# A change to a kernel

A Trainium2 kernel in Tile. Each change is traced through the code before it is run; then its result is given, and at the end why.

## The reference

~~~python
import numpy as np
def setup_inputs():
    n_experts, capacity, hidden, expert_hidden = 8, 256, 512, 2048
    return {
        "x": np.random.randn(n_experts, capacity, hidden).astype(np.float32),
        "w1": np.random.randn(n_experts, hidden, expert_hidden).astype(np.float32),
        "w2": np.random.randn(n_experts, expert_hidden, hidden).astype(np.float32),
        "b1": np.random.randn(n_experts, expert_hidden).astype(np.float32),
        "b2": np.random.randn(n_experts, hidden).astype(np.float32),
    }
def reference(x: np.ndarray, w1: np.ndarray, w2: np.ndarray,
              b1: np.ndarray, b2: np.ndarray) -> np.ndarray:
    h = np.matmul(x, w1) + b1[:, np.newaxis, :]
    h = np.maximum(h, 0)
    return (np.matmul(h, w2) + b2[:, np.newaxis, :]).astype(np.float32)
import numpy as _np_drawn
_drawn = setup_inputs
def setup_inputs():
    _np_drawn.random.seed(5911908)
    return _drawn()
~~~

## The kernel

This version passes the check below.

~~~python
from contextlib import ExitStack
import concourse.bass as bass
import concourse.tile as tile
from concourse import bass_utils, mybir
from concourse._compat import with_exitstack
@with_exitstack
def kernel_body(
    ctx: ExitStack,
    tc: tile.TileContext,
    x: bass.AP,
    w1: bass.AP,
    w2: bass.AP,
    b1: bass.AP,
    b2: bass.AP,
    out: bass.AP,
):
    nc = tc.nc
    fp32 = mybir.dt.float32
    fp16 = mybir.dt.float16
    relu_of = mybir.ActivationFunctionType.Relu
    E, T, H = x.shape
    M = w1.shape[2]
    P = 128
    nTB = T // P
    nKC = H // P
    nJ = M // P
    B = 32
    nB = P // B
    LAG = 3
    NW = 3
    NX = 4
    NH = LAG + 1
    NPH = 4
    GROUPS = {0: 4, 4: 2}
    GROUP_OF = {f + i: (f, n) for f, n in GROUPS.items() for i in range(n)}
    FIRST = {0: 1, 1: 1, 2: 2, 4: 4}
    X_OF = {f + i: (f, n, i) for f, n in FIRST.items() for i in range(n)}
    HALVED = (E - 2, E - 1)
    CUT = nJ // 2
    nQ = 2
    QJ = nJ // nQ
    ENDS = nTB * nQ
    def sb(name, shape, dt=fp16):
        return nc.alloc_sbuf_tensor(name, shape, dt).ap()
    w1_f = sb("w1sb", [P, NW * nKC * M + nJ])
    w1_sb = w1_f[:, 0 : NW * nKC * M].rearrange("p (n kc m) -> p n kc m", n=NW, kc=nKC)
    w2_sb = sb("w2sb", [P, NW, nJ, H])
    hT = sb("hTsb", [P, NH, nJ, T])
    xT = sb("xTsb", [P, NX, nKC, T])
    x16 = {f: sb(f"x16_{f}", [P, n * nTB, H]) for f, n in FIRST.items()}
    grouped = {f: sb(f"outg{f}", [P, n * nTB, H], fp32) for f, n in GROUPS.items()}
    pair = [sb(f"pair{i}", [P, nTB, H], fp32) for i in range(2)]
    b2_sb = sb("b2sb", [1, E * H])
    b1_rows = sb("b1rows", [E * nB, M // nB], fp32)
    b1T = sb("b1T", [P, nJ * B + nB - 1], fp32)
    ident = sb("ident", [P, P])
    ones1 = sb("ones1", [1, P])
    steps = hT[:, NH - 1, 0 : B * B // T, :].rearrange("p a (n c) -> p (a n) c", c=B)
    steps_turned = hT[:, NH - 1, B * B // T : 2 * B * B // T, :].rearrange(
        "p a (n c) -> p (a n) c", c=B)
    ph = [nc.alloc_psum_tensor(f"ph{i}", [P, 512], fp32).ap() for i in range(NPH)]
    po = nc.alloc_psum_tensor("po", [P, 2, nTB, 512], fp32).ap()
    def sem(name):
        return nc.alloc_semaphore(name)
    s_xg = {f: sem(f"s_xg{f}") for f in FIRST}
    s_w1 = [sem(f"s_w1_{e}") for e in range(E)]
    s_w2 = {(e, h): sem(f"s_w2_{e}_{h}") for e in range(E) for h in range(2 if e in HALVED else 1)}
    s_b1 = sem("s_b1")
    s_b2 = sem("s_b2")
    s_out = {e: sem(f"s_out{e}") for e in (0, 4, E - 2)}
    memsets = sem("memsets")
    turned_steps = sem("turned_steps")
    made_ident = sem("made_ident")
    cast = sem("cast")
    halves = sem("halves")
    pt_full = sem("pt_full")
    xT_full = sem("xT_full")
    b1T_full = sem("b1T_full")
    w1_in = sem("w1_in")
    w2_in = sem("w2_in")
    ph_full = sem("ph_full")
    ph_free = sem("ph_free")
    po_full = sem("po_full")
    po_free_a = sem("po_free_a")
    po_free_d = sem("po_free_d")
    def rows_of(e):
        return P // GROUP_OF[e][1] if e in GROUP_OF else P
    def x_rows(e):
        return FIRST[X_OF[e][0]] * nTB
    def relu(e, j):
        rows = rows_of(e)
        R = x_rows(e)
        to, columns = hT[:, e % NH, j, :], ph[j % NPH][:, 0:T]
        if T // rows > R:
            m = T // rows // R
            to = to.rearrange("p (m r i) -> p m r i", m=m, r=R)
            columns = columns.rearrange("p (r i m) -> p m r i", r=R, m=m)
        else:
            m = R // (T // rows)
            to = to.rearrange("p (r i m) -> p r i m", m=m, i=rows // m)
            columns = columns.rearrange("p (m r i) -> p r i m", m=m, i=rows // m)
        at = j * B + e * nB + nB - 1
        return nc.scalar.activation(
            out=to, in_=columns, func=relu_of, bias=b1T[:, at : at + 1], scale=1.0)
    def result(e):
        if e in GROUP_OF:
            first, n = GROUP_OF[e]
            return grouped[first], (e - first) * (P // n), P // n, n
        return pair[e - (E - 2)], 0, P, 1
    def evict(e, tb, k, copy):
        t, at, rows, split = result(e)
        return copy(
            out=t[at : at + rows, tb * split + k, :],
            in_=po[k * rows : (k + 1) * rows, e % 2, tb, 0:H])
    def pieces(e, tb, on_scalar):
        split = result(e)[3]
        lo = min(2, split) if e == 0 and tb == 0 else (split if tb else 0)
        return range(0, lo) if on_scalar else range(lo, split)
    def out_of(first, n):
        return out[first : first + n].rearrange("e (p r) h -> (e p) r h", r=n * nTB)
    x32 = {e: pair[e] for e in range(2)}
    x32[2] = grouped[0][:, 0 : FIRST[2] * nTB, :]
    def x_of(first):
        n = FIRST[first]
        return x[first : first + n].rearrange("e (p r) h -> (e p) r h", r=n * nTB)
    def run_sync():
        s = nc.sync
        for first in (0, 1, 2):
            s.dma_start(out=x32[first], in_=x_of(first)).then_inc(s_xg[first], 16)
            if first == 1:
                s.dma_start(
                    out=b1_rows, in_=b1.rearrange("e (b i) -> (e b) i", b=nB)).then_inc(s_b1, 16)
        for step in range(E + LAG):
            if step < E:
                s.wait_ge(s_w1[step], 16)
                s.sem_inc(w1_in, 1)
            if step >= LAG:
                e = step - LAG
                for h in range(2):
                    if (e, h) in s_w2:
                        s.wait_ge(s_w2[e, h], 16)
                    s.sem_inc(w2_in, nQ // 2)
                    if e == E - 1 and h == 0:
                        s.wait_ge(po_free_a, E)
                        s.wait_ge(po_free_d, E)
                        s.dma_start(out=out_of(E - 2, 1), in_=pair[0]).then_inc(s_out[E - 2], 16)
    def run_gpsimd():
        g = nc.gpsimd
        def load_w1(e):
            if e >= NW:
                g.wait_ge(ph_full, nJ * (e - NW + 1))
            g.dma_start(
                out=w1_sb[:, e % NW], in_=w1[e].rearrange("(p kc) m -> p kc m", kc=nKC)
            ).then_inc(s_w1[e], 16)
        def load_w2(e):
            if e >= NW:
                g.wait_ge(po_full, ENDS * (e - NW + 1))
            src = w2[e].rearrange("(p j) h -> p j h", j=nJ)
            cuts = (0, CUT, nJ) if e in HALVED else (0, nJ)
            for h, (lo, hi) in enumerate(zip(cuts, cuts[1:])):
                g.dma_start(
                    out=w2_sb[:, e % NW, lo:hi], in_=src[:, lo:hi]).then_inc(s_w2[e, h], 16)
        load_w1(0)
        g.dma_start(
            out=b2_sb, in_=b2.rearrange("e h -> (e h)").rearrange("(o f) -> o f", o=1)
        ).then_inc(s_b2, 16)
        g.memset(steps, 0.0).then_inc(memsets, 1)
        g.memset(ident, 0.0).then_inc(memsets, 1)
        g.memset(ones1, 1.0).then_inc(memsets, 1)
        g.wait_ge(memsets, 1)
        g.memset(steps.rearrange("p n c -> p (n c)")[:, :: B + 1], 1.0).then_inc(memsets, 1)
        for step in range(1, E + LAG):
            if step < E:
                if step == 4:
                    g.dma_start(out=x16[step], in_=x_of(step)).then_inc(s_xg[step], 16)
                load_w1(step)
            if step >= LAG:
                load_w2(step - LAG)
        g.wait_ge(s_w2[E - 1, 0], 16)
        for first in sorted(GROUPS, reverse=True):
            done = 1 + first + GROUPS[first]
            g.wait_ge(po_free_a, done)
            g.wait_ge(po_free_d, done)
            g.dma_start(out=out_of(first, GROUPS[first]), in_=grouped[first]).then_inc(
                s_out[first], 16)
    def run_scalar():
        a = nc.scalar
        a.sem_inc(ph_free, NPH)
        a.sem_inc(po_free_a, 1)
        a.wait_ge(turned_steps, 1)
        a.wait_ge(memsets, 4)
        for b in range(nB):
            part = slice(b * B, (b + 1) * B)
            ins = a.copy(out=ident[part, part], in_=steps_turned[part, :, 0])
        ins.then_inc(made_ident, 1)
        a.wait_ge(s_xg[2], 16)
        a.copy(out=x16[2], in_=x32[2]).then_inc(cast, 1)
        a.wait_ge(b1T_full, 1)
        for step in range(E + LAG):
            if step < E:
                for j in range(nJ):
                    a.wait_ge(ph_full, nJ * step + j + 1)
                    if j == 0 and step >= NH:
                        a.wait_ge(po_full, ENDS * (step - NH + 1))
                    relu(step, j).then_inc(ph_free, 1)
            if step >= LAG:
                e = step - LAG
                todo = [(tb, k) for tb in range(nTB) for k in pieces(e, tb, True)]
                for n, (tb, k) in enumerate(todo):
                    a.wait_ge(po_full, ENDS * (e + 1) - 1 + tb)
                    if e == E - 1 or e == E - 2:
                        a.wait_ge(halves, 2)
                    ins = evict(e, tb, k, a.copy)
                ins.then_inc(po_free_a, 1)
    def run_vector():
        v = nc.vector
        v.sem_inc(po_free_d, 1)
        v.wait_ge(memsets, 4)
        v.transpose(out=steps_turned, in_=steps).then_inc(turned_steps, 1)
        for e in range(2):
            v.wait_ge(s_xg[e], 16)
            v.tensor_copy(out=x16[e], in_=x32[e]).then_inc(halves, 1)
        for e in range(2):
            v.wait_ge(pt_full, e + 1)
            v.tensor_copy(
                out=xT[:, e],
                in_=ph[2 + e].bitcast(fp16).rearrange("p (kc t) -> p kc t", kc=nKC),
            ).then_inc(xT_full, 1)
        v.wait_ge(s_b1, 16)
        for b in range(nB):
            ins = v.transpose(
                out=b1T[b * B : (b + 1) * B, nB - 1 - b : nB - 1 - b + nJ * B],
                in_=b1_rows.rearrange("r (i j) -> r j i", j=nJ))
        ins.then_inc(b1T_full, 1)
        def turn(e):
            first, n, at = X_OF[e]
            R, wide = n * nTB, P // n
            if at == 0:
                v.wait_ge(*((cast, 1) if first == 2 else (s_xg[first], 16)))
            if e >= NX:
                v.wait_ge(ph_full, nJ * (e - NX + 1))
            to = xT[:, e % NX].rearrange("p kc (r i) -> p kc r i", r=R)
            for half in range(wide // B):
                p0 = at * wide + half * B
                for b in range(nB):
                    src = x16[first][p0 : p0 + B, :, b * (H // nB) : (b + 1) * (H // nB)]
                    ins = v.transpose(
                        out=to[b * B : (b + 1) * B, :, :, half * B : (half + 1) * B],
                        in_=src.rearrange("p r (i kc) -> p kc r i", kc=nKC))
            ins.then_inc(xT_full, 1)
        turn(2)
        turn(3)
        for e in range(E):
            if e + NX < E:
                turn(e + NX)
            todo = [(tb, k) for tb in range(nTB) for k in pieces(e, tb, False)]
            for tb, k in todo:
                v.wait_ge(po_full, ENDS * (e + 1) - 1 + tb)
                ins = evict(e, tb, k, v.tensor_copy)
            ins.then_inc(po_free_d, 1)
    def run_tensor():
        t = nc.tensor
        t.wait_ge(made_ident, 1)
        for e in range(2):
            t.wait_ge(halves, e + 1)
            pt = ph[2 + e].bitcast(fp16).rearrange("p (kc r i) -> p kc r i", kc=nKC, r=nTB)
            for r in range(nTB):
                rows = x16[e][:, r, :].rearrange("p (i kc) -> p kc i", kc=nKC)
                for kc in range(nKC):
                    ins = t.transpose(out=pt[:, kc, r, :], in_=rows[:, kc, :], identity=ident)
            ins.then_inc(pt_full, 1)
        t.wait_ge(xT_full, 2)
        t.wait_ge(memsets, 4)
        t.wait_ge(s_b2, 16)
        mult, mod, least = (getattr(mybir.AluOpType, n) for n in ("mult", "python_mod", "min"))
        xT_f = xT.rearrange("p n kc t -> p (n kc t)")
        w2_f = w2_sb.rearrange("p n j h -> p (n j h)")
        hT_f = hT.rearrange("p n j t -> p (n j t)")
        po_f = po.rearrange("p n tb h -> p (n tb h)")
        names = ("due", "w1_at", "x_at", "due2", "w2_at", "h_at", "o_at", "b_at", "next_e", "all_h", "next_s")
        due, w1_at, x_at, due2, w2_at, h_at, o_at, b_at, next_e, all_h, next_s = (
            t.alloc_register(n) for n in names)
        t.reg_mov(x_at, 0)
        for r in (w1_at, due2, w2_at, h_at, o_at, b_at, next_e):
            t.reg_add(r, x_at, 0)
        t.reg_add(due, x_at, 2)
        t.reg_add(next_s, x_at, 1)
        def val(r, top, low=0):
            return t.snap(r, min_val=low, max_val=top)
        def turn_over(r, by, size):
            t.reg_add(r, r, by)
            t.reg_alu(r, r, size, mod)
        def ahead(*aps, weights=False):
            t.keepalive_nop([t.lower_ap(ap, for_matmul_weights=weights) for ap in aps])
        def w1_cols(at, i, kc):
            return w1_f[:, bass.ds(at + (kc * M + i), M)].rearrange(
                "p (q j) -> p q j", j=nJ)[:, :, 0]
        with t.Fori(0, E + LAG) as s:
            with t.If(s < E):
                turn = val(next_s, E, 1)
                t.wait_ge(w1_in, turn)
                t.wait_ge(xT_full, turn)
                t.reg_add(next_s, next_s, 1)
                x_e = val(x_at, (NX - 1) * nKC * T)
                x_cols = [xT_f[:, bass.ds(x_e + kc * T, T)] for kc in range(nKC)]
                ahead(*x_cols[0:2])
                ahead(*x_cols[2:4])
                with t.Fori(0, nJ // NPH):
                    w1_j = val(w1_at, (NW - 1) * nKC * M + nJ - NPH)
                    for i in range(NPH):
                        if i % 2 == 0:
                            t.wait_ge(ph_free, val(due, E * nJ, 1))
                        for kc in range(nKC):
                            if kc % 2 == 0:
                                ahead(w1_cols(w1_j, i, kc), w1_cols(w1_j, i, kc + 1), weights=True)
                            if i % 2 == 1 and kc == nKC - 1:
                                t.reg_add(due, due, 2)
                            ins = t.matmul(
                                out=ph[i][:, 0:T],
                                lhsT=w1_cols(w1_j, i, kc),
                                rhs=x_cols[kc],
                                start=(kc == 0),
                                stop=(kc == nKC - 1),
                            )
                        ins.then_inc(ph_full, 1)
                    t.reg_add(w1_at, w1_at, NPH)
                turn_over(w1_at, nKC * M - nJ, NW * nKC * M)
                turn_over(x_at, nKC * T, NX * nKC * T)
            with t.If(s >= LAG):
                o = val(o_at, nTB * 512)
                b_e = val(b_at, (E - 1) * H)
                for tb in range(nTB):
                    t.matmul(
                        out=po_f[:, bass.ds(o + tb * 512, H)],
                        lhsT=ones1,
                        rhs=b2_sb[0:1, bass.ds(b_e, H)],
                        start=True,
                        stop=False,
                        skip_group_check=True,
                    )
                with t.Fori(0, nQ):
                    t.reg_add(due2, due2, 1)
                    t.wait_ge(w2_in, val(due2, nQ * E, 1))
                    w_e = val(w2_at, (NW * nJ - QJ) * H)
                    h_e = val(h_at, (NH * nJ - QJ) * T)
                    for tb in range(nTB):
                        for j in range(QJ):
                            ins = t.matmul(
                                out=po_f[:, bass.ds(o + tb * 512, H)],
                                lhsT=hT_f[:, bass.ds(h_e + (j * T + tb * P), P)],
                                rhs=w2_f[:, bass.ds(w_e + j * H, H)],
                                start=False,
                                stop=(j == QJ - 1),
                                skip_group_check=True,
                            )
                        ins.then_inc(po_full, 1)
                    turn_over(w2_at, QJ * H, NW * nJ * H)
                    turn_over(h_at, QJ * T, NH * nJ * T)
                turn_over(o_at, nTB * 512, 2 * nTB * 512)
                t.reg_add(b_at, b_at, H)
                t.reg_add(next_e, next_e, 1)
                t.reg_alu(all_h, next_e, nJ, mult)
                t.reg_add(all_h, all_h, nJ + NPH)
                t.reg_alu(all_h, all_h, E * nJ + NPH, least)
                done, turned = val(next_e, E, 1), val(all_h, E * nJ + NPH, 1)
                t.wait_ge(po_free_a, done)
                t.wait_ge(po_free_d, done)
                t.wait_ge(ph_free, turned)
    with tc.tile_critical(sync_engine=mybir.EngineType.SP, no_gpsimd_drain=True):
        run_gpsimd()
        run_sync()
        run_scalar()
        run_vector()
        run_tensor()
        nc.sync.wait_ge(po_free_a, 1 + E)
        nc.sync.wait_ge(po_free_d, 1 + E)
    last = tc.keep_in_program_order(nc.sync.dma_start(out=out_of(E - 1, 1), in_=pair[1]))
    with tc.issue_after(last.ins):
        landed = nc.sync.alloc_register("landed")
        nc.sync.reg_mov(landed, 16)
        whole = nc.sync.snap(landed, min_val=1, max_val=16)
        for done in s_out.values():
            nc.sync.wait_ge(done, whole)
        nc.sync.sem_inc(memsets, 1)
_INS = ['x', 'w1', 'w2', 'b1', 'b2']
_OUTS = [((8, 256, 512), 'float32')]
def kernel(**inputs):
    import numpy as _np
    import concourse.bacc as _bacc
    import concourse.tile as _tile
    from concourse import mybir as _mybir
    from concourse.bass_utils import run_bass_kernel_spmd as _run
    nc = _bacc.Bacc("TRN2", target_bir_lowering=False, num_devices=1)
    arrays, args = {}, []
    for name in _INS:
        a = _np.ascontiguousarray(inputs[name])
        if a.dtype.kind in "iu":
            a = a.astype(_np.int64)
        arrays[f"in_{name}_dram"] = a
        args.append(nc.dram_tensor(f"in_{name}_dram", a.shape, _mybir.dt.from_np(a.dtype), kind="ExternalInput").ap())
    for i, (shape, dtype) in enumerate(_OUTS):
        dt = _mybir.dt.from_np(_np.dtype(dtype))
        args.append(nc.dram_tensor(f"out_{i}_dram", shape, dt, kind="ExternalOutput").ap())
    with _tile.TileContext(nc) as tc:
        kernel_body(tc, *args)
    r = _run(nc, [arrays], core_ids=[0])
    got = tuple(r.results[0][f"out_{i}_dram"] for i in range(len(_OUTS)))
    return got[0]
~~~

## The check

Each version is built for the chip and then run in the instruction-level simulator with its race detector on. The run must end, and the outputs must be finite and agree with the reference within bounds. A version can fail by a data race, a semaphore race, a deadlock, NaN or inf, wrong values, a read of memory that it has not written, or a refusal by the build. The simulator fills memory that was never written with NaN and refuses most reads of bytes that still belong to an earlier tile. Tile gives a tile its slot at its first write; tiles of one tag take their slots in the order in which the code first writes them, while other ready work may be reordered; a deadlock over slots is found when the kernel is built.

## Change 1, to the kernel above

~~~diff
--- before.py
+++ after.py
@@ -62,17 +62,16 @@
     po = nc.alloc_psum_tensor("po", [P, 2, nTB, 512], fp32).ap()
     def sem(name):
         return nc.alloc_semaphore(name)
-    s_xg = {f: sem(f"s_xg{f}") for f in FIRST}
+    s_xg = {f: sem(f"s_xg{f}") for f in FIRST if f > 2}
     s_w1 = [sem(f"s_w1_{e}") for e in range(E)]
     s_w2 = {(e, h): sem(f"s_w2_{e}_{h}") for e in range(E) for h in range(2 if e in HALVED else 1)}
-    s_b1 = sem("s_b1")
     s_b2 = sem("s_b2")
     s_out = {e: sem(f"s_out{e}") for e in (0, 4, E - 2)}
     memsets = sem("memsets")
     turned_steps = sem("turned_steps")
     made_ident = sem("made_ident")
     cast = sem("cast")
-    halves = sem("halves")
+    cast2 = sem("cast2")
     pt_full = sem("pt_full")
     xT_full = sem("xT_full")
     b1T_full = sem("b1T_full")
@@ -125,11 +124,6 @@
         return x[first : first + n].rearrange("e (p r) h -> (e p) r h", r=n * nTB)
     def run_sync():
         s = nc.sync
-        for first in (0, 1, 2):
-            s.dma_start(out=x32[first], in_=x_of(first)).then_inc(s_xg[first], 16)
-            if first == 1:
-                s.dma_start(
-                    out=b1_rows, in_=b1.rearrange("e (b i) -> (e b) i", b=nB)).then_inc(s_b1, 16)
         for step in range(E + LAG):
             if step < E:
                 s.wait_ge(s_w1[step], 16)
@@ -171,9 +165,11 @@
         g.memset(steps.rearrange("p n c -> p (n c)")[:, :: B + 1], 1.0).then_inc(memsets, 1)
         for step in range(1, E + LAG):
             if step < E:
-                if step == 4:
+                if step in s_xg:
                     g.dma_start(out=x16[step], in_=x_of(step)).then_inc(s_xg[step], 16)
                 load_w1(step)
+            if step == 1:
+                tc.wait_critical_data_deps()
             if step >= LAG:
                 load_w2(step - LAG)
         g.wait_ge(s_w2[E - 1, 0], 16)
@@ -193,8 +189,7 @@
             part = slice(b * B, (b + 1) * B)
             ins = a.copy(out=ident[part, part], in_=steps_turned[part, :, 0])
         ins.then_inc(made_ident, 1)
-        a.wait_ge(s_xg[2], 16)
-        a.copy(out=x16[2], in_=x32[2]).then_inc(cast, 1)
+        a.copy(out=x16[2], in_=x32[2]).then_inc(cast2, 1)
         a.wait_ge(b1T_full, 1)
         for step in range(E + LAG):
             if step < E:
@@ -209,7 +204,7 @@
                 for n, (tb, k) in enumerate(todo):
                     a.wait_ge(po_full, ENDS * (e + 1) - 1 + tb)
                     if e == E - 1 or e == E - 2:
-                        a.wait_ge(halves, 2)
+                        a.wait_ge(cast, 2)
                     ins = evict(e, tb, k, a.copy)
                 ins.then_inc(po_free_a, 1)
     def run_vector():
@@ -218,15 +213,13 @@
         v.wait_ge(memsets, 4)
         v.transpose(out=steps_turned, in_=steps).then_inc(turned_steps, 1)
         for e in range(2):
-            v.wait_ge(s_xg[e], 16)
-            v.tensor_copy(out=x16[e], in_=x32[e]).then_inc(halves, 1)
+            v.tensor_copy(out=x16[e], in_=x32[e]).then_inc(cast, 1)
         for e in range(2):
             v.wait_ge(pt_full, e + 1)
             v.tensor_copy(
                 out=xT[:, e],
                 in_=ph[2 + e].bitcast(fp16).rearrange("p (kc t) -> p kc t", kc=nKC),
             ).then_inc(xT_full, 1)
-        v.wait_ge(s_b1, 16)
         for b in range(nB):
             ins = v.transpose(
                 out=b1T[b * B : (b + 1) * B, nB - 1 - b : nB - 1 - b + nJ * B],
@@ -236,7 +229,7 @@
             first, n, at = X_OF[e]
             R, wide = n * nTB, P // n
             if at == 0:
-                v.wait_ge(*((cast, 1) if first == 2 else (s_xg[first], 16)))
+                v.wait_ge(*((s_xg[first], 16) if first in s_xg else (cast2, 1)))
             if e >= NX:
                 v.wait_ge(ph_full, nJ * (e - NX + 1))
             to = xT[:, e % NX].rearrange("p kc (r i) -> p kc r i", r=R)
@@ -262,7 +255,7 @@
         t = nc.tensor
         t.wait_ge(made_ident, 1)
         for e in range(2):
-            t.wait_ge(halves, e + 1)
+            t.wait_ge(cast, e + 1)
             pt = ph[2 + e].bitcast(fp16).rearrange("p (kc r i) -> p kc r i", kc=nKC, r=nTB)
             for r in range(nTB):
                 rows = x16[e][:, r, :].rearrange("p (i kc) -> p kc i", kc=nKC)
@@ -366,7 +359,14 @@
                 t.wait_ge(po_free_a, done)
                 t.wait_ge(po_free_d, done)
                 t.wait_ge(ph_free, turned)
-    with tc.tile_critical(sync_engine=mybir.EngineType.SP, no_gpsimd_drain=True):
+    for to, rows in (
+        (x32[0], x_of(0)),
+        (x32[1], x_of(1)),
+        (b1_rows, b1.rearrange("e (b i) -> (e b) i", b=nB)),
+        (x32[2], x_of(2)),
+    ):
+        tc.keep_in_program_order(nc.sync.dma_start(out=to, in_=rows))
+    with tc.tile_critical(sync_engine=mybir.EngineType.Pool, no_gpsimd_drain=True):
         run_gpsimd()
         run_sync()
         run_scalar()
~~~

### Trace

1. Hunks in order.
- Semaphores: `s_xg` keeps only key 4; `s_b1` is removed; `halves` becomes `cast2`.
- `run_sync`: the loads of `x32[0]`, `x32[1]`, `b1_rows`, `x32[2]` leave the section, with their increments.
- `run_gpsimd`: `step == 4` becomes `step in s_xg`; `tc.wait_critical_data_deps()` is added after `load_w1(1)`.
- `run_scalar`: `a.wait_ge(s_xg[2], 16)` is removed; the copy increments `cast2`; the late wait is on `cast`, 2.
- `run_vector`: the waits on `s_xg[e]` and `s_b1` are removed; the two casts increment `cast`; `turn` waits on `cast2` or `s_xg[4]`.
- `run_tensor`: waits on `cast`, e + 1.
- Tail: the four loads are issued on `nc.sync` before `tile_critical`; `sync_engine` goes from SP to Pool.

2. Renamed semaphores. `cast` is incremented only by the two VectorE copies, reaching 1 and then 2. TensorE waits for 1 and 2, ScalarE waits for 2 at e = 6 and 7. This is the old `halves` count exactly. `cast2` has one increment, from `a.copy(out=x16[2], ...)`, and reaches 1. No line still names `halves` or `s_b1`, and `s_xg[0..2]` are no longer indexed. Each wait has a single source of increments.

3. `turn` and `step in s_xg`. `X_OF` gives 2 → (2, 2, 0), 3 → (2, 2, 1), 4 → (4, 4, 0), 5..7 → (4, 4, 1..3). `turn(2)` has at = 0 and first = 2, which is not in `s_xg`, so it waits on `cast2` ≥ 1. `turn(3)` has at = 1 and follows on the same queue. `turn(4)` waits on `s_xg[4]` ≥ 16. On Pool, `step in s_xg` holds for step 4 only. Both conditions select what they selected before.

4. The four moved loads. They write `pair[0]`, `pair[1]`, `b1_rows` and `grouped[0][:, 0:4, :]`, with unchanged shapes, dtype and queue, and no cast. They now carry no hand-written increment. Their readers inside the section are:
- VectorE `tensor_copy(out=x16[e], in_=x32[e])`, e = 0, 1;
- ScalarE `a.copy(out=x16[2], in_=x32[2])`;
- VectorE `transpose(... in_=b1_rows...)`, four times.
The Trainium skill, page "DMA: Bandwidth & Descriptors", states that the completion semaphore is the ordering a kernel has for a DMA's data. So some wait by Tile must stand between these loads and those readers.

5. Where that wait sits. Without the new call, the section is scheduled as one unit and would start after its inputs. The call `tc.wait_critical_data_deps()` is traced once, inside `run_gpsimd`, at step 1. Its body is not printed. Its name, its position in Pool's stream and `sync_engine=...Pool` indicate a wait on Pool's queue at that point for the outside loads. The question is whether each reader is ordered after that point by a printed line.

6. Pool's stream up to that point: `load_w1(0)`; the `b2_sb` DMA; memsets of `steps`, `ident`, `ones1` (`memsets` 1, 2, 3); `g.wait_ge(memsets, 1)`; the diagonal memset (`memsets` 4); `load_w1(1)`; then the call. All four of Pool's increments of `memsets` come before the call. After it Pool issues `load_w1(2)`, `load_w1(3)` behind `ph_full` ≥ 16, and `load_w2(0)`. The first increment produced behind the call is `s_w1[2]`.

7. VectorE's stream: `sem_inc(po_free_d, 1)`; `wait_ge(memsets, 4)`; the transpose into `steps_turned`; then at once `tensor_copy(out=x16[0], in_=x32[0])`. Does `memsets` ≥ 4 imply that `pair[0]` has landed? By step 6 the value 4 is reached before Pool arrives at the call, and no memset depends on an SP load. No printed wait covers `pair[0]`, and the same holds for `pair[1]` in the next copy. The load of `x32[0]` is 256 × 512 × 4 = 524,288 bytes and shares the DMA engines with the `w1[0]` load of 4 MiB source bytes.

8. ScalarE's stream: `turned_steps` ≥ 1, `memsets` ≥ 4, four copies into `ident`, then `a.copy(out=x16[2], in_=x32[2])`. Both waits trace back to the memsets only. `x32[2]` is the last of the four loads, 1 MiB, and the one wait that named it was removed. This read has no printed guard either.

9. `b1_rows`: the transposes follow `pt_full` ≥ 2, which follows `cast` ≥ 2 and `made_ident`. That chain passes through steps 7 and 8 and never through Pool's call. `s_b1` was the only link to this load, so this read is also open on the printed lines.

10. The other reading. The call may release every engine of the section: each of the other engines would be held at the section's entry until Pool passes the call, while Pool's earlier instructions run ahead. Is the code consistent with that? What Pool does before the call touches `w1_sb`, `b2_sb`, `steps`, `ident`, `ones1`, none of which the moved loads write. Pool itself never reads `x32` or `b1_rows` as inputs, so a wait that bound Pool alone would protect none of the four readers. `run_gpsimd()` is traced first, so the call precedes every traced instruction of the other engines. Naming Pool as `sync_engine` fits an engine that signals the rest. All three facts fit a call that gates the other engines. This corrects step 5: the indication there covers where the wait sits, not whom it releases. Under this reading steps 7 to 9 close at `tc.wait_critical_data_deps()`.

11. Deadlock under that reading. Pool's only wait before the call is `g.wait_ge(memsets, 1)`, met by its own memset. The SP loads are issued before the section and wait on nothing inside it. `a.sem_inc(ph_free, NPH)` and the `po_free` seeds come later but Pool needs `ph_full` only from step 3. No cycle forms.

12. Later writes to the same bytes. `grouped[0]` is overwritten by `evict(0, ...)`. ScalarE's pieces follow its own copy: its wait on `ph_full` at step 2 covers matmuls that waited for `xT_full` ≥ 3, which `turn(2)` raises after waiting on `cast2`. VectorE's pieces follow `turn(2)`, which waited on `cast2`. `pair[0]` and `pair[1]` are overwritten at e = 6, 7: ScalarE waits on `cast` ≥ 2, and VectorE, which made those reads itself, has waited on `pt_full` ≥ 2, which TensorE raises after its wait on `cast` ≥ 2. These guards match the old ones under new names.

13. Tail. The section still ends with SP waiting on `po_free_a` and `po_free_d` ≥ 9, then the `pair[1]` store and the waits on `s_out[0]`, `s_out[4]`, `s_out[6]` ≥ 16. Pool's stores of `grouped[4]` and `grouped[0]` are covered by those waits, independent of `sync_engine`. No allocation changes.

14. Weighing. Counts, legality, reuse and the tail close in steps 2, 3, 11, 12 and 13. The riskiest new access is VectorE's read of `x32[0]`, with ScalarE's read of `x32[2]` next. No hand-written semaphore orders them; what can is Tile's wait, at the section's entry or at `tc.wait_critical_data_deps()`. If it binds Pool alone and nothing holds VectorE at the section's entry, a data race on `pair[0]` is met first. The structure in step 10, where a Pool-only wait would serve no reader, favours a call that holds the other engines, so a pass is forecast, with the race as the main alternative.

Verdict before the run: it passes the check (chance of passing: 66 in 100).

### Result

The version passed the check.

## Why change 1 passed

A near version read memory that it had not written, or went out of bounds:

~~~text
RuntimeError: Attempt to read data for sbuf tensor pair0_59 (id: 21) accessed memory that's potentially conflicting with
  - pair0_60 (line 48, id: 22)
~~~

From that version to this one (the hunks that bear on the fault; 11 others are left out):

~~~diff
--- before.py
+++ after.py
@@ -43,8 +43,4 @@
     def sb(name, shape, dt=fp16):
         return nc.alloc_sbuf_tensor(name, shape, dt).ap()
-    def sb_twice(name, shape):
-        at = nc.sbuf_base
-        sb(f"{name}_room", shape, fp32)
-        return [nc.alloc_sbuf_tensor_at(name, shape, fp32, offset=at).ap() for _ in range(2)]
     w1_f = sb("w1sb", [P, NW * nKC * M + nJ])
     w1_sb = w1_f[:, 0 : NW * nKC * M].rearrange("p (n kc m) -> p n kc m", n=NW, kc=nKC)
@@ -53,8 +49,8 @@
     xT = sb("xTsb", [P, NX, nKC, T])
     x16 = {f: sb(f"x16_{f}", [P, n * nTB, H]) for f, n in FIRST.items()}
-    grouped = {f: sb_twice(f"outg{f}", [P, n * nTB, H]) for f, n in GROUPS.items()}
-    pair = [sb_twice(f"pair{i}", [P, nTB, H]) for i in range(2)]
+    grouped = {f: sb(f"outg{f}", [P, n * nTB, H], fp32) for f, n in GROUPS.items()}
+    pair = [sb(f"pair{i}", [P, nTB, H], fp32) for i in range(2)]
     b2_sb = sb("b2sb", [1, E * H])
-    b1_rows, b1_rows_early = sb_twice("b1rows", [E * nB, M // nB])
+    b1_rows = sb("b1rows", [E * nB, M // nB], fp32)
     b1T = sb("b1T", [P, nJ * B + nB - 1], fp32)
     ident = sb("ident", [P, P])
@@ -123,6 +118,6 @@
     def out_of(first, n):
         return out[first : first + n].rearrange("e (p r) h -> (e p) r h", r=n * nTB)
-    x32 = {e: pair[e][0] for e in range(2)}
-    x32[2] = grouped[0][0][:, 0 : FIRST[2] * nTB, :]
+    x32 = {e: pair[e] for e in range(2)}
+    x32[2] = grouped[0][:, 0 : FIRST[2] * nTB, :]
     def x_of(first):
         n = FIRST[first]
@@ -171,7 +166,9 @@
         for step in range(1, E + LAG):
             if step < E:
-                if step == 4:
+                if step in s_xg:
                     g.dma_start(out=x16[step], in_=x_of(step)).then_inc(s_xg[step], 16)
                 load_w1(step)
+            if step == 1:
+                tc.wait_critical_data_deps()
             if step >= LAG:
                 load_w2(step - LAG)
@@ -218,6 +214,5 @@
         v.transpose(out=steps_turned, in_=steps).then_inc(turned_steps, 1)
         for e in range(2):
-            v.wait_ge(s_xg[e], 16)
-            v.tensor_copy(out=x16[e], in_=x32[e]).then_inc(halves, 1)
+            v.tensor_copy(out=x16[e], in_=x32[e]).then_inc(cast, 1)
         for e in range(2):
             v.wait_ge(pt_full, e + 1)
@@ -366,12 +360,11 @@
                 t.wait_ge(po_free_d, done)
                 t.wait_ge(ph_free, turned)
-    def early(out, in_, landed):
-        load = tc.keep_in_program_order(nc.sync.dma_start(out=out, in_=in_))
-        load.then_inc(landed, 16)
-        tc.no_tile_sem_insts.add(load.ins.name)
-    for first in (0, 1):
-        early(pair[first][1], x_of(first), s_xg[first])
-    early(b1_rows_early, b1.rearrange("e (b i) -> (e b) i", b=nB), s_b1)
-    early(grouped[0][1][:, 0 : FIRST[2] * nTB, :], x_of(2), s_xg[2])
+    for to, rows in (
+        (x32[0], x_of(0)),
+        (x32[1], x_of(1)),
+        (b1_rows, b1.rearrange("e (b i) -> (e b) i", b=nB)),
+        (x32[2], x_of(2)),
+    ):
+        tc.keep_in_program_order(nc.sync.dma_start(out=to, in_=rows))
     with tc.tile_critical(sync_engine=mybir.EngineType.Pool, no_gpsimd_drain=True):
         run_gpsimd()
~~~

The weakest place is VectorE's `v.tensor_copy(out=x16[e], in_=x32[e])`, whose wait on `s_xg[e]` is gone. Two things keep it right.

The first is the name. The moved load `(x32[0], x_of(0))` writes `pair[0]`, the tensor the copy reads. The near version's `sb_twice` put two tensors at one offset: `early(pair[first][1], ...)` wrote the second, while `x32 = {e: pair[e][0] ...}` read the first. The message names that pair of tensors, a read of `pair0_59` conflicting with `pair0_60`, but no instruction; the reader is likely this copy. The rule comes from the message and the check: for most reads, bytes must be read under the tensor that wrote them. That version still had `v.wait_ge(s_xg[e], 16)`, so its refusal concerned ownership, not order.

The second is the order. The Trainium skill, page "DMA: Bandwidth & Descriptors", gives the completion semaphore as the ordering for a DMA's data. Here no hand-written semaphore links the four loads to their readers, so the wait is Tile's: with one name it can see the dependency. It is placed at the section's entry or by `tc.wait_critical_data_deps()`, whose body is not printed. The race detector reported nothing. The near version also lacked that call, but its loads carried hand-written semaphores; no run shown has these four loads left to Tile without the call, and the simulator pass settles nothing about the chip.

The trace in hindsight. Step 10 decided the forecast by taking `tc.wait_critical_data_deps()` to hold the other engines. That was an inference from placement, since the body is not printed; step 5's guess, step 11's deadlock check and step 14's weighing rest on the same unseen lines. Step 4 listed the loads' destinations and readers as the same tensors, which is what the near version lacked, but did not treat it as a risk. The result settles the doubts of steps 7 to 9 for the simulator: the reads of `x32[0]`, `x32[1]`, `x32[2]` and `b1_rows` are ordered behind their loads. It does not show whether that order comes from the call or from the section's entry.

To carry over. When a load moves out of a `tile_critical` section, check that it writes the same tensor object its readers inside name, since the simulator refuses most reads through a second tensor at the same offset even behind a correct semaphore wait. Then find, for each removed wait, what orders that reader behind the load's completion.
